# Transformer stack: convolution, attention, mixture-of-experts, hybrid and MLP layers, final norm

A Trainium2 kernel in Tile, and a series of changes to it. Each change is traced through the code, then its result is given.

The kernel records the engine instructions of its stages in a `Recorder`, orders them itself in `flush`, and gives each tile outside the constant pool a place such as one of the large or general slots, each place being its own tag with `bufs=1`. Most weights are loaded by DMA into raw tiles, split by ScalarE and VectorE into a high and a low half, and multiplied on TensorE with three products per pair in `mm3`. The first `flush` covers the convolution, feed-forward, windowed attention and mixture-of-experts stages; an `If` then handles experts with more than 128 rows, and a second `run` covers two hybrid and MLP layers and the final norm. The activations `xT` and the memory keys and values in `m2` sit in a constant pool, and Tile derives all semaphores from the tile accesses and frees a tile's slot once all its accessors are done.

## The inputs

The reference program's inputs, by name, type and shape:

~~~text
x: float32 [1, 256, 1024]
mem: float32 [1, 256, 1024]
mem_norm_g: float32 [1024]
w_mem_kv: float32 [1024, 512]
mem_k_norm_g: float32 [64]
cv_attn_norm_g: float32 [1, 1024]
cv_w_in: float32 [1, 1024, 1792]
cv_b_glu: float32 [1, 1536]
cv_dw_w: float32 [1, 31, 768]
cv_dw_b: float32 [1, 768]
cv_ln_g: float32 [1, 768]
cv_ln_b: float32 [1, 768]
cv_memq_norm_g: float32 [1, 64]
cv_w_out: float32 [1, 1024, 1024]
cv_ffn_norm_g: float32 [1, 1024]
cv_w_gate: float32 [1, 1024, 2816]
cv_w_up: float32 [1, 1024, 2816]
cv_w_down: float32 [1, 2816, 1024]
sw_attn_norm_g: float32 [1, 1024]
sw_w_in: float32 [1, 1024, 1536]
sw_q_norm_g: float32 [1, 64]
sw_k_norm_g: float32 [1, 64]
sw_sinks: float32 [1, 12]
sw_memq_norm_g: float32 [1, 64]
sw_w_out: float32 [1, 1024, 1024]
sw_ffn_norm_g: float32 [1, 1024]
sw_router: float32 [1, 1024, 8]
sw_we_gate: float32 [1, 8, 1024, 3584]
sw_we_up: float32 [1, 8, 1024, 3584]
sw_we_down: float32 [1, 8, 3584, 1024]
mem_2: float32 [1, 256, 1024]
norm_mix_2: float32 [2, 1024]
w_in_2: float32 [2, 1024, 5632]
w_proj_a_2: float32 [2, 128, 1024]
w_proj_b_2: float32 [2, 384, 1024]
w_proj_m_2: float32 [2, 256, 1024]
w_out_2: float32 [2, 1024, 1024]
norm_mem_2: float32 [2, 1024]
w_mem_kv_2: float32 [2, 1024, 512]
norm_mlp_2: float32 [2, 1024]
w_up_2: float32 [2, 1024, 4096]
w_down_2: float32 [2, 4096, 1024]
norm_final_2: float32 [1024]
~~~

## The kernel

This version passes the check below. Parts that the changes do not touch are left out, as marked.

~~~python
import heapq
from bisect import insort
from contextlib import ExitStack
import numpy as np
import concourse.bass as bass
import concourse.tile as tile
from concourse import mybir
F32 = mybir.dt.float32
F32R = mybir.dt.float32r
I32 = mybir.dt.int32
AF = mybir.ActivationFunctionType
OP = mybir.AluOpType
AX = mybir.AxisListType
PSUM = bass.MemoryType.PSUM
S = 256
D = 1024
KT = D // 128
HD = 64
NE = 8
FE = 3584
FD = 2816
FM = 4096
CC = 768
CW = 31
BIG = 1000.0
RMS_EPS = 1e-6
LN_EPS = 1e-5
SWA_PAIRS = ((0, 3), (1, 4), (2, 5), (6, 9), (7, 10), (8, 11))
PE_TAPS = 13
TAP_BIAS = 0
LATE = True
ATT_BIAS = 0
EARLY = 6
AHEAD = 1
LOAD_SHIFT = 0
Q_BIAS = 0
MEM1_BIAS = 15e3
MEM_AT = 2, 114
GATHER_AT = 2
MEM_BIAS = (0, 0)
LOAD_FIRST = 1e9
SPLIT_LEAD = 10e3
N_LARGE = 34
N_GEN = 20
N_RAW = 30
RAW_LEAST = 8
N_HALF = 16
MARGIN = 2
SWA_ORDER = (1, 0, 2)
SWA_MEM_FIRST = False
N_SMALL = 20
WINDOW = 128
TICK = 10240 / 3
TAIL = 0.0
SLOT_LAG = 150.0
def _ws(w):
    n = w.shape[1] // 256
    return w.reshape(-1, 128, n, 2, 128).transpose(2, 1, 3, 0, 4)
def _n256(w):
    return w.reshape(2, 4, 128, 256).transpose(2, 0, 1, 3)
def _nat(w):
    n = w.shape[1] // 512
    return w.reshape(2, 2, 2, 128, n, 512).transpose(4, 0, 3, 1, 2, 5)
def _dn(w):
    return w.reshape(-1, 2, 1, 128, w.shape[1]).transpose(0, 3, 1, 2, 4)
def _tT(x):
    return x.T.reshape(4, 2, 128, S).transpose(0, 2, 1, 3)
def _col(v):
    return v.reshape(-1, 128).T
def _pairs_cols():
    return np.concatenate([np.arange(h * HD, (h + 1) * HD) for p in SWA_PAIRS for h in p])
PCOLS = {}
# ... lines 73 to 107 left out
    def mask(ok):
        q0 = ok(p, j)
        b0 = ok(p + 128, j)
        b1 = ok(p + 128, j + 128)
        return np.concatenate([q0, b0, b1], 1)
# ... lines 113 to 125 left out
    def add(n, a):
        nonlocal at
        a = np.ascontiguousarray(a, dtype=f)
        cols[n] = (at, a.shape[1])
        out.append(a)
        at += a.shape[1]
# ... lines 132 to 147 left out
CONSTS, CCOLS, ALIBI = _consts()
def layout(i):
# ... lines 150 to 173 left out
    W = i["w_in_2"]
# ... lines 175 to 190 left out
class Op:
    __slots__ = ("eng", "fn", "args", "kw", "dur", "lat", "deps", "users", "left", "ready", "prio", "tiles", "end", "gate", "tail", "load", "seq", "done", "work")
class Lane:
    def __init__(self, rec, eng, real):
        self.rec, self.eng, self.real = rec, eng, real
    def __getattr__(self, name):
        fn = getattr(self.real, name)
        def call(*args, **kw):
            self.rec.add(self.eng, name, fn, args, kw)
        return call
class Places:
    def __init__(self, name, n, pool, form):
        self.name, self.pool, self.form = name, pool, form
        self.free = [0.0] * n
    def best(self):
        t, i = min(((v, i) for i, v in enumerate(self.free) if v is not None), default=(None, None))
        return None if i is None else (t, self, i)
class Kind:
    def __init__(self, *places):
        self.places = places
        self.tiles, self.first, self.held = [], 0, []
    def best(self, now):
        got = None
        for p in self.places:
            q = p.best()
            if q is not None and q[0] <= now:
                return q
            if q is not None and (got is None or q[0] < got[0]):
                got = q
        return got
class Tile:
    __slots__ = ("kind", "index", "shape", "dtype", "left", "end", "slot", "at", "start", "last", "live", "gone")
    def make(self):
        p, i = self.slot
        self.at = p.pool.tile(list(self.shape), self.dtype, name=f"{p.name}{i}", tag=f"{p.name}{i}", bufs=1)
class View:
    __slots__ = ("tile", "path", "form")
    def __init__(self, tile_, path, form):
        self.tile, self.path, self.form = tile_, path, form
    def __getitem__(self, key):
        return View(self.tile, self.path + (("__getitem__", (key,), {}),), self.form[key])
    def rearrange(self, *a, **k):
        return View(self.tile, self.path + (("rearrange", a, k),), self.form.rearrange(*a, **k))
    def bitcast(self, *a):
        return View(self.tile, self.path + (("bitcast", a, {}),), self.form.bitcast(*a))
    def to_broadcast(self, *a):
        return View(self.tile, self.path + (("to_broadcast", a, {}),), self.form.to_broadcast(*a))
# ... lines 238 to 242 left out
    def place(self):
        ap = self.tile.at
        for name, a, k in self.path:
            ap = getattr(ap, name)(*a, **k)
        return ap
class Recorder:
    def __init__(self, tc):
        self.tc = tc
        nc = tc.nc
        self.tensor, self.vector = Lane(self, "PE", nc.tensor), Lane(self, "DVE", nc.vector)
        self.scalar, self.sync = Lane(self, "ACT", nc.scalar), Lane(self, "SP", nc.sync)
        self.ops, self.access, self.kinds = [], {}, {}
        self.free = {}
        self.clock = 0.0
        self.bias = 0
        self.shift = 0
        self.tick = [0, 0.0, 0.0]
        self.total = 0
# ... lines 261 to 276 left out
    def region(ap):
        if isinstance(ap, View):
            key, row = ap.tile, ap.form.ap[0][0]
        else:
            key = ap.tensor.name if hasattr(ap.tensor, "tag_meta") else None
            if key is None:
                return None
            row = ap.ap[0][0]
        if ap.space == PSUM:
            return key, (0, 128, 0, 1 << 30)
        p0, f0 = divmod(ap.offset, row) if row else (0, ap.offset)
        return key, (p0, p0 + ap.ap[0][1], f0, f0 + 1 + sum((c - 1) * st for st, c in ap.ap[1:]))
    @staticmethod
    def cost(eng, name, outs, ins, kw):
        def n(ap):
            r = 1
            for _, c in ap.ap[1:]:
                r *= c
            return r
# ... lines 296 to 306 left out
        w = max(n(a) for a in outs[:1] + ins[:1])
        ps = any(a.space == PSUM for a in outs[:1] + ins)
        if eng == "ACT":
            vec = sum(1 for k in ("scale", "bias", "accum_out") if hasattr(kw.get(k), "ap"))
            return 0.833 * w + (51 if ps else 93) + 93 * vec, 0.0
        vec = sum(1 for a in ins[1:] if n(a) == 1 and name in ("tensor_scalar", "scalar_tensor_tensor"))
        fast = name in ("tensor_scalar", "tensor_copy", "memset") and not ps
        return (0.52 if fast else 1.04) * w + 66 + 62 * vec, 0.0
    def add(self, eng, name, fn, args, kw):
        aps = [a for a in args if hasattr(a, "ap")] + [v for k, v in kw.items() if hasattr(v, "ap") and k != "accum_out"]
        outs, ins = aps[:1], aps[1:]
        if hasattr(kw.get("accum_out"), "ap"):
            outs = outs + [kw["accum_out"]]
        op = Op()
        op.eng, op.fn, op.args, op.kw = eng, fn, args, kw
        if eng == "ACT" and name == "dma_start":
            op.eng = "SPA"
        op.dur, op.lat = self.cost(eng, name, outs, ins, kw)
# ... lines 325 to 331 left out
        op.done = False
        op.load = self.bias + self.shift
        for write, group in ((False, ins), (True, outs)):
            for ap in group:
                got = self.region(ap)
                if got is None:
                    continue
                key, r = got
                if isinstance(key, Tile) and key not in op.tiles:
                    key.left += 1
                    op.tiles.append(key)
# ... lines 343 to 346 left out
                for o, q, w in self.access.get(key, ()):
                    hit = r[0] < q[1] and q[0] < r[1] and r[2] < q[3] and q[2] < r[3]
                    if hit and (write or w) and o is not op:
                        op.deps.add(o)
                    if not (write and hit and r[0] <= q[0] and q[1] <= r[1] and r[2] <= q[2] and q[3] <= r[3]):
                        keep.append((o, q, w))
                keep.append((op, r, write))
                self.access[key] = keep
        self.ops.append(op)
    def stream(self, t, op):
# ... lines 357 to 366 left out
        return t
    def hold(self, aps):
        for ap in aps:
            ap.tile.left += 1
            ap.tile.last = 1 << 60
    def release(self, aps):
        for ap in aps:
            self.drop(ap.tile, 0.0)
    def drop(self, t, end):
        t.left -= 1
        t.end = max(t.end, end)
        if t.left == 0:
            t.gone = True
            p, i = t.slot
            p.free[i] = t.end + SLOT_LAG
            t.kind.held.remove(t)
            self.moved += 1
    def flush(self, aside=False):
        before = dict(self.free)
        ops, self.ops = self.ops, []
        if not ops:
            return
        self.issue(ops)
        if aside:
            self.free = before
            top = max(before.values())
            for op in ops:
                op.end = min(op.end, top)
            for c in self.kinds.values():
                for p in c.places:
                    p.free = [v if v is None else min(v, top) for v in p.free]
                for t in c.tiles:
                    t.end = min(t.end, top)
    def fits(self, t):
# ... lines 401 to 404 left out
        if k is raw:
# ... lines 406 to 408 left out
            at = min(self.front, t.last)
            need = self.need[at - self.base:t.last - self.base + 1].copy()
            for o in gen.held:
                if o.start > at:
                    need[:o.start - at] += 1
            wide = max(sum(1 for o in gen.held if o.slot[0] is large), int(need.max()) - N_GEN)
            used = len(raw.held) + max(len(half.held), N_HALF)
            return used + skipped + 1 + wide + MARGIN <= N_LARGE
        n = sum(len(p.free) for p in k.places)
        if k is half:
# ... lines 419 to 421 left out
        if k is gen:
            n -= loads
            if len(gen.held) >= n:
                return False
        ahead = sum(1 for o in k.held if o.index > t.index)
        for i in range(t.index - 1, k.first - 1, -1):
            o = k.tiles[i]
            if o.slot is None:
                if o.live + ahead + 1 > n:
                    return False
            elif not o.gone:
                ahead += 1
        return True
# ... lines 435 to 474 left out
        def push(op):
            for t in op.gate:
                if t.slot is None and t.index >= t.kind.first + WINDOW:
                    far.setdefault(t.kind, []).append(op)
                    return
            insort(lanes[op.eng], (op.prio, id(op), op))
            dirty.add(op.eng)
# ... lines 482 to 566 left out
class Net:
    def __init__(self, ctx, tc, a, out):
        self.tc, self.a, self.out = tc, a, out
        self.ctx = ctx
        pool = lambda n, b, **k: ctx.enter_context(tc.tile_pool(name=n, bufs=b, **k))
# ... lines 572 to 575 left out
        form = self.const.tile([128, 1024], F32, name="form")
# ... lines 577 to 580 left out
        nc.kinds["bank"] = Kind(Places("bank", 8, bank, bank.tile([128, 512], F32, name="form", tag="bank0")))
        self.ct = self.const.tile([128, CONSTS.shape[1]], F32, name="ct")
        self.pt = self.const.tile([128, sum(n for _, n in PCOLS.values())], F32, name="pt")
        self.xT = [self.const.tile([128, 2, S], F32, name=f"xT{k}") for k in range(4)]
        small = CCOLS["ident"][0]
        def rest():
            for k in range(1, 4):
                nc.sync.dma_start(self.xT[k], a["xT"][k])
# ... lines 589 to 596 left out
    def P(self, n, i=0, w=1):
        at = PCOLS[n][0] + i
        return self.pt[:, at:at + w]
    def C(self, n, i=0, w=None):
        at, full = CCOLS[n]
        return self.ct[:, at + i:at + i + (full if w is None else w)]
    def mm(self, name="mm"):
        return self.nc.tile("bank", [128, 512])
    def acc(self, name="acc"):
        return self.nc.tile("bank", [128, 512])
    def t(self, shape, dtype=F32, name="g"):
        return self.nc.tile("gen", shape, dtype)
    def sm(self, n, name="s"):
        return self.nc.tile("small", [128, n])
    def sm3(self, a, b, name="s"):
        return self.sm(a * b, name).rearrange("p (a b) -> p a b", a=a)
    def load(self, src, between=None):
        nc = self.nc
        nc.bias = -LOAD_FIRST - nc.shift * (1 - LOAD_SHIFT)
        parts = []
        for i in range(2):
            raw = nc.tile("raw", list(src.shape[:1] + src.shape[2:]))
            nc.sync.dma_start(raw, src[:, i])
            if between and i == 0:
                between()
            hi = nc.tile("half", raw.shape, F32R)
            lo = nc.tile("half", raw.shape, F32R)
            nc.bias = -SPLIT_LEAD
            nc.scalar.activation(hi, raw, AF.Copy)
            nc.vector.tensor_tensor(lo, raw, hi, op=OP.subtract)
            nc.bias = -LOAD_FIRST - nc.shift * (1 - LOAD_SHIFT)
            parts.append((hi, lo))
        nc.bias = 0
        return parts
    def early(self, ts, src):
        self.nc.bias = -LOAD_FIRST
        for k, t in enumerate(ts):
            self.nc.sync.dma_start(t, src[k])
        self.nc.bias = 0
    def load_raw(self, src):
        nc = self.nc
        nc.bias = -LOAD_FIRST - nc.shift * (1 - LOAD_SHIFT)
        parts = []
        for i in range(2):
            parts.append(nc.tile("raw", list(src.shape[:1] + src.shape[2:])))
            nc.sync.dma_start(parts[i], src[:, i])
        nc.bias = 0
        return parts
    def mm3(self, out, a, b, start, stop, skip=False):
        nc = self.nc
        nc.tensor.matmul(out, a[0], b[0], start=start, stop=False, skip_group_check=skip)
        nc.tensor.matmul(out, a[0], b[1], start=False, stop=False, skip_group_check=skip)
        nc.tensor.matmul(out, a[1], b[0], start=False, stop=stop, skip_group_check=skip)
    def ws(self, out, w, feed, ks=None):
        for i in range(2):
            hi, lo = w[i]
            kk = list(range(len(feed)) if ks is None else ks)
            for n, k in enumerate(kk):
                self.mm3(out[:, i * S:(i + 1) * S], (hi[:, k], lo[:, k]), feed[k], n == 0, n == len(kk) - 1)
    def nat(self, outs, feed, w, k0):
        for i, (hi, lo) in enumerate(w):
            nk = hi.shape[1]
            for j, o in enumerate(outs):
                js = slice(j * 128, (j + 1) * 128)
                for q in range(nk):
                    k = k0 + i * nk + q
                    f = feed[k]
                    self.mm3(o, (f[0][:, js], f[1][:, js]), (hi[:, q], lo[:, q]), k == 0, k == KT - 1)
    def n256(self, out, feed, w):
        for i, (hi, lo) in enumerate(w):
            for j in range(2):
                js = slice(j * 128, (j + 1) * 128)
                for q in range(4):
                    k = 4 * i + q
                    f = feed[k]
                    self.mm3(out[:, j * 256:(j + 1) * 256], (f[0][:, js], f[1][:, js]), (hi[:, q], lo[:, q]),
                             k == 0 and j == 0, k == KT - 1, skip=True)
    def rsqrt(self, y, v, shape):
        nc = self.nc
        t = self.t(shape, F32, "nt") if shape[-1] > 64 else self.sm(shape[-1], "nt")
        nc.vector.tensor_scalar(y.bitcast(I32), v.bitcast(I32), 1, None, op0=OP.logical_shift_right)
        nc.vector.tensor_scalar(y.bitcast(I32), y.bitcast(I32), -1.0, float(0x5F3759DF), op0=OP.mult, op1=OP.add)
        for _ in range(3):
            nc.vector.tensor_tensor(t, y, y, op=OP.mult)
            nc.vector.scalar_tensor_tensor(t, t, -0.5, v, op0=OP.mult, op1=OP.mult)
            nc.vector.scalar_tensor_tensor(y, t, 1.5, y, op0=OP.add, op1=OP.mult)
# ... lines 683 to 732 left out
    def split(self, h, l, src, scale=None):
        nc = self.nc
        if scale is None:
            nc.scalar.activation(h, src, AF.Copy)
            nc.vector.tensor_tensor(l, src, h, op=OP.subtract)
        else:
            nc.scalar.activation(h, src, AF.Copy, scale=scale)
            nc.vector.scalar_tensor_tensor(l, src, scale, h, op0=OP.mult, op1=OP.subtract)
# ... lines 741 to 759 left out
    def head_norm(self, x, n):
        nc = self.nc
        sq = self.t([128, 512], F32, "hsq")
        xv = x.rearrange("p (h d) -> p h d", d=HD)
        nc.scalar.activation(sq[:, :n * HD], x, AF.Square)
        v = self.sm(8, "hv")
        y = self.sm(8, "hy")
        nc.vector.tensor_reduce(v[:, :n], sq[:, :n * HD].rearrange("p (h d) -> p h d", d=HD), axis=AX.X, op=OP.add)
        nc.vector.tensor_scalar(v[:, :n], v[:, :n], 1.0 / HD, RMS_EPS, op0=OP.mult, op1=OP.add)
        self.rsqrt(y[:, :n], v[:, :n], [128, n])
        nc.vector.tensor_tensor(xv, xv, y[:, :n, None].to_broadcast([128, n, HD]), op=OP.mult)
    def attend(self, groups, full, ot, sink=None):
        nc = self.nc
        W = 512 if full else 384
        spans = ((0, 256), (256, 256)) if full else ((0, 128), (128, 256))
        po = None
        for gi, heads in enumerate(groups):
# ... lines 777 to 780 left out
            for hi, h in enumerate(heads):
# ... lines 782 to 785 left out
                if full:
                    nc.vector.tensor_reduce(mx[:, hi, :2], p.rearrange("p (a b) -> p a b", a=2), axis=AX.X, op=OP.max)
                    sc.append((p, s))
                    continue
                sc.append((s, s))
                for j, (o, w) in enumerate(spans):
# ... lines 792 to 794 left out
            nm = self.sm(2, "nm")
            if sink is not None:
                nc.vector.tensor_scalar(nm, mx[:, n - 1, 0:2], sink(gi), -1.0, op0=OP.max, op1=OP.mult)
            else:
# ... lines 799 to 804 left out
            for hi in range(1, n):
                nc.vector.tensor_tensor(tot, tot, sm[:, hi, :], op=OP.add)
            if sink is not None:
                es = self.sm(2, "es")
                nc.scalar.activation(es, nm, AF.Exp, bias=sink(gi))
# ... lines 810 to 833 left out
    def outs(self, n):
        ts = [self.t([128, 2, S], F32R, "ot") for _ in range(n)]
        return [(t[:, 0], t[:, 1]) for t in ts]
    def mem_heads(self, qT, kT, v):
        hs = []
        for h in range(4):
            r = slice((h % 2) * 64, (h % 2) * 64 + 64)
            t = h // 2
            hs.append([dict(
                q=lambda j, r=r, t=t: qT[r, t, j * 128:(j + 1) * 128],
                k=lambda nb, r=r, t=t: kT[r, t, :nb * 128],
                v=lambda b, h=h: v[b][:, h * HD:(h + 1) * HD])])
        return hs
    def mem_first(self):
# ... lines 848 to 851 left out
        for k in range(KT):
            x = mT[k // 2][:, k % 2]
            nc.scalar.activation(x, x, AF.Copy, scale=self.P("mem_g", k))
        kn = [self.t([128, 512], F32, "mkn") for _ in range(2)]
        ps = [self.mm(), self.mm()]
        for u in range(2):
            w = self.load_raw(self.a["w_mkv"][0, u])
            for i in range(2):
                for j in range(2):
                    for q in range(2):
                        k = 4 * u + 2 * i + q
                        nc.tensor.matmul(ps[j], mT[k // 2][:, k % 2, j * 128:(j + 1) * 128], w[i][:, q],
                                         start=k == 0, stop=k == KT - 1)
        for j in range(2):
            nc.scalar.activation(kn[j], ps[j], AF.Copy, scale=rc[:, j:j + 1])
            self.head_norm(kn[j][:, :256], 4)
        self.mkT = self.t([128, 2, S], F32, "mkT")
# ... lines 869 to 872 left out
    def residual(self, w_src, feed, groups):
        nc = self.nc
        for mp in range(4):
            w = self.load(w_src[mp])
            p = self.acc("pres")
            last = groups[-1][-1]
            for ks in groups:
                for i in range(2):
                    for k in ks:
                        self.mm3(p[:, i * S:(i + 1) * S], (w[i][0][:, k], w[i][1][:, k]), feed[k],
                                 k == groups[0][0] and i == 0, k == last, skip=True)
            nc.vector.tensor_tensor(self.xT[mp], self.xT[mp], p.rearrange("p (a s) -> p a s", a=2), op=OP.add)
    def conv_layer(self):
# ... lines 886 to 890 left out
        U = [self.t([128, CW - 1 + S], F32, f"U{t}") for t in range(6)]
# ... lines 892 to 894 left out
        def taps(t):
            nc.bias = TAP_BIAS
            dt = [nc.tile("raw", [128, 8, 128]) for _ in range(2)]
# ... lines 898 to 901 left out
            for n, tap in enumerate(range(CW - PE_TAPS, CW)):
                dg = dt[n // 8][:, n % 8]
                nc.scalar.activation(dg, self.C("ident"), AF.Copy, scale=self.P("dw_w", t * CW + tap))
                nc.tensor.matmul(pd, dg, U[t][:, tap:tap + S], start=n == 0 and t % 2 == 0,
                                 stop=n == PE_TAPS - 1, skip_group_check=True)
            if t % 2:
# ... lines 908 to 910 left out
        for c in range(3):
            wa, wg = self.load(a["cv_in"][c]) if c else self.first, self.load(a["cv_in"][3 + c])
            pa, pg = self.mm(), self.mm()
            self.ws(pa, wa, f)
# ... lines 915 to 934 left out
        nc.shift = Q_BIAS
        wq = self.load(a["cv_qm"])
        qn = self.t([128, 2, 256], F32, "qn")
        p = self.mm()
        self.n256(p, f, wq)
        for j in range(2):
            nc.scalar.activation(qn[:, j, :], p[:, j * 256:(j + 1) * 256], AF.Copy, scale=rc[:, j:j + 1])
            self.head_norm(qn[:, j, :], 4)
        qT = self.t([128, 2, S], F32, "qmT")
# ... lines 944 to 949 left out
        for t in range(EARLY, 6):
            taps(t)
        if not LATE:
            mo = self.outs(2)
            self.attend(self.mem_heads(qT, self.mkT, self.mv), True, mo)
        self.fill(0)
        pm = self.mm("pm")[:, :S]
        for t in range(6):
            nc.tensor.matmul(pm, self.C("ones_ln"), cv[t // 2][:, t % 2], start=t == 0, stop=t == 5)
        mean = self.t([128, S], F32, "mean")
        nc.scalar.activation(mean, pm, AF.Copy)
        pv = self.mm("pv")
        for t in range(3):
# ... lines 963 to 965 left out
            for i in range(2):
                for j in range(2):
                    nc.tensor.matmul(pv[:, j:j + 1], sq[:, i, j * 128:(j + 1) * 128], self.C("ones_ln", 0, 1),
                                     start=t == 0 and i == 0 and j == 0, stop=t == 2 and i == 1, skip_group_check=True)
        var = self.sm(2, "lvar")
        nc.vector.tensor_scalar(var, pv[:, 0:2], LN_EPS, None, op0=OP.add)
# ... lines 972 to 991 left out
    def ffn_layer(self):
# ... lines 993 to 1002 left out
        for u in range(n):
            wg, wu = self.load(a["cv_gate"][u]), self.load(a["cv_up"][u])
            pg, pu = self.mm(), self.mm()
            self.ws(pg, wg, f)
# ... lines 1007 to 1016 left out
            if prev:
                self.down(acc, self.load(a["cv_down"][u - 1]), *prev, u == 1, False)
            prev = hh, hl
        self.down(acc, self.load(a["cv_down"][n - 1]), *prev, False, True)
        for mp in range(4):
            nc.vector.tensor_tensor(self.xT[mp], self.xT[mp], acc[mp].rearrange("p (a s) -> p a s", a=2), op=OP.add)
    def down(self, acc, w, hh, hl, first, last):
        for m in range(8):
            ms = slice(m * 128, (m + 1) * 128)
            for i, (wh, wl) in enumerate(w):
                self.mm3(acc[m // 2][:, (m % 2) * S:(m % 2 + 1) * S], (wh[:, 0, ms], wl[:, 0, ms]),
                         (hh[:, i], hl[:, i]), first and i == 0 and m % 2 == 0, last and i == 1, skip=True)
    def swa_layer(self):
        nc, a = self.nc, self.a
# ... lines 1031 to 1033 left out
        for c in SWA_ORDER:
            ps = [self.mm(), self.mm()]
            for u in range(2):
                w = self.load(a["sw_in"][c, u])
                self.nat(ps, f, w, 4 * u)
            for j in range(2):
                nc.scalar.activation(pr[c][j], ps[j], AF.Copy, scale=rc[:, j:j + 1])
                if c < 2:
                    self.head_norm(pr[c][j], 8)
# ... lines 1043 to 1055 left out
        if SWA_MEM_FIRST:
            self.attend(self.mem_heads(mT, self.mkT, self.mv), True, ot[6:])
        self.fill(1)
        bias = {}
        for h in range(12):
# ... lines 1061 to 1073 left out
        self.attend(gs, False, ot[:6], sink=lambda g: self.P("sinks", order[g]))
        if not SWA_MEM_FIRST:
            self.attend(self.mem_heads(mT, self.mkT, self.mv), True, ot[6:])
        self.residual(a["sw_out"], ot, ([6, 7], [0, 1, 2, 3], [4, 5]) if SWA_MEM_FIRST else ([0, 1], [2, 3], [4, 5], [6, 7]))
    def route(self):
# ... lines 1079 to 1121 left out
        self.most = self.const.tile([1, 1], I32, name="mosti")
# ... lines 1123 to 1131 left out
        nc.vector.reciprocal(gsum, gsum)
        nc.vector.tensor_tensor(self.gate, lg, gsum[:, :, None].to_broadcast([128, 2, NE]), op=OP.mult)
        self.xn = [[[self.t([128, 512], F32R, "xn") for c in range(2)] for part in range(2)] for j in range(2)]
        for j in range(2):
            for c in range(2):
                p = self.mm("pxn")
                for i in range(4):
                    k = 4 * c + i
                    nc.tensor.transpose(p[:, i * 128:(i + 1) * 128], xg[k // 2][:, k % 2, j * 128:(j + 1) * 128],
                                        self.C("ident"))
                self.split(self.xn[j][0][c], self.xn[j][1][c], p, scale=rc[:, j:j + 1])
    def onehot(self, e, base):
        nc = self.nc
        both = [self.t([128, 2, 128], F32R, "onehot") for j in range(2)]
        for j in range(2):
            for i in range(2):
                at = self.pos[:, j, e + i:e + i + 1]
                if base:
                    nc.vector.tensor_scalar(both[j][:, i], self.C("slot"), base, at, op0=OP.add, op1=OP.is_equal)
                else:
                    nc.vector.tensor_scalar(both[j][:, i], self.C("slot"), at, None, op0=OP.is_equal)
        return both
    def gather(self, oh):
        nc = self.nc
        G = [[[], []], [[], []]]
        for part in range(2):
            for c in range(4):
                if c % 2 == 0:
                    g = [self.t([128, 4, 128], F32R, "G") for _ in range(2)]
                p = self.acc("pga")
                for i in range(2):
                    at = (2 * c + i) % 4 * 128
                    for j in range(2):
                        nc.tensor.matmul(p[:, i * S:(i + 1) * S], self.xn[j][part][c // 2][:, at:at + 128],
                                         oh[j].rearrange("p a b -> p (a b)"), start=j == 0, stop=j == 1)
                for x in range(2):
                    q = 2 * (c % 2)
                    nc.scalar.activation(g[x][:, q:q + 2], p.rearrange("p (i x s) -> p i x s", i=2, x=2)[:, :, x], AF.Copy)
                    G[x][part] += [g[x][:, q], g[x][:, q + 1]]
        return G
    def scatter(self, oh, e, y):
        nc = self.nc
        pt = self.acc("pmt")
        for j in range(2):
            nc.tensor.transpose(pt[:, j * 128:(j + 1) * 128], oh[j].bitcast(F32), self.C("ident"))
        for j in range(2):
            nc.tensor.matmul(pt[:, 256:257], oh[j].bitcast(F32), self.gate[:, j, e:e + 1], start=j == 0, stop=j == 1)
        pT = self.t([128, S], F32R, "ohT")
        nc.scalar.activation(pT, pt[:, :S], AF.Copy)
        gs = self.sm(1, "gs")
        nc.vector.tensor_copy(gs, pt[:, 256:257])
        for mp in range(4):
            if mp % 2 == 0:
                yh = self.t([128, 512], F32R, "yh")
                yl = self.t([128, 512], F32R, "yl")
                self.split(yh, yl, y[mp // 2], scale=gs)
            p = self.acc("psc")
            for i in range(2):
                cs = slice((2 * (mp % 2) + i) * 128, (2 * (mp % 2) + i + 1) * 128)
                nc.tensor.matmul(p[:, i * S:(i + 1) * S], yh[:, cs], pT, start=True, stop=False)
                nc.tensor.matmul(p[:, i * S:(i + 1) * S], yl[:, cs], pT, start=False, stop=True)
            nc.vector.tensor_tensor(self.xT[mp], self.xT[mp], p.rearrange("p (a s) -> p a s", a=2), op=OP.add)
    def moe(self):
        self.route()
        self.experts()
        self.ahead = [self.load(self.a["c0_qk"][0, u]) for u in range(AHEAD)]
        routed = [t for j in self.xn for p in j for t in p] + [self.pos, self.gate]
        self.nc.hold(routed)
        self.nc.hold([t for w in self.ahead for p in w for t in p])
        self.nc.flush()
        most = self.tc.nc.values_load(self.most[0:1, 0:1], min_val=0, max_val=S)
        with self.tc.If(most > 128):
            self.experts(128.0)
            self.nc.flush(aside=True)
        self.nc.release(routed)
    def experts(self, base=0.0):
        nc, a = self.nc, self.a
        nf = FE // 512
        steps = [(e, c) for e in range(NE) for c in range(nf)]
        oh, G, Y, H, T = {}, {}, {}, {}, {}
        def prepare(e):
            both = self.onehot(e, base)
            got = self.gather(both)
            for i in range(2):
                oh[e + i] = [both[j][:, i] for j in range(2)]
                G[e + i] = got[i]
        def proj(name, e, c):
            Gh, Gl = G[e]
            p = self.mm()
            for u in range(2):
                for h, (wh, wl) in enumerate(self.load(a[name][e, c, u])):
                    for i in range(2):
                        k = 4 * u + 2 * h + i
                        self.mm3(p, (Gh[k], Gl[k]), (wh[:, i], wl[:, i]), k == 0, k == KT - 1)
            return p
        def turn(e, c):
            g = H.pop((e, c))
            pt = self.acc("pht")
            for i in range(4):
                nc.tensor.transpose(pt[:, i * 128:(i + 1) * 128], g[:, i * 128:(i + 1) * 128], self.C("ident"))
            hh = self.t([128, 4, 128], F32R, "ehh")
            hl = self.t([128, 4, 128], F32R, "ehl")
            self.split(hh.rearrange("p a b -> p (a b)"), hl.rearrange("p a b -> p (a b)"), pt)
            T[e, c] = hh, hl
        def down(e, c):
            hh, hl = T.pop((e, c))
            if c == 0:
                Y[e] = [self.acc("y0"), self.acc("y1")]
            for u in range(2):
                for i, (wh, wl) in enumerate(self.load(a["e_down"][e, 2 * c + u])):
                    k = 2 * u + i
                    for n in range(2):
                        ns = slice(n * 512, (n + 1) * 512)
                        self.mm3(Y[e][n], (hh[:, k], hl[:, k]), (wh[:, 0, ns], wl[:, 0, ns]), c == 0 and k == 0,
                                 c == nf - 1 and k == 3)
            if c == nf - 1:
                self.scatter(oh[e], e, Y[e])
        prepare(0)
        if not base:
            self.fill(2)
        for n, (e, c) in enumerate(steps):
            if not base:
                self.fill(100 + n)
            pg = proj("e_gate", e, c)
            if n:
                turn(*steps[n - 1])
            pu = proj("e_up", e, c)
            g = self.t([128, 512], F32, "eg")
            nc.scalar.activation(g, pg, AF.Silu)
            nc.vector.tensor_tensor(g, pu, g, op=OP.mult)
            H[e, c] = g
            if n:
                down(*steps[n - 1])
            if c == GATHER_AT and e % 2 and e + 1 < NE:
                prepare(e + 1)
        turn(*steps[-1])
        down(*steps[-1])
    def fill(self, at):
        for l in range(2):
            if MEM_AT[l] == at:
                self.nc.shift = MEM_BIAS[l]
                self.mem_second(l)
                self.nc.shift = 0
    def mem_second(self, l):
        nc, a = self.nc, self.a
        mT = [self.t([128, 2, S], F32, f"m2T{k}") for k in range(4)]
        self.early(mT, a["mem2T"])
        rc = self.rstd(mT)
        rb = self.bcast(rc)
        for k in range(KT):
            x = mT[k // 2][:, k % 2]
            nc.scalar.activation(x, x, AF.Copy, scale=self.P("memn_g", l * 8 + k))
        kT = self.const.tile([128, 2, S], F32, name=f"m2k{l}")
        v = self.const.tile([128, 2, 256], F32, name=f"m2v{l}")
# ... lines 1286 to 1288 left out
            for k in range(KT):
                nc.tensor.matmul(p[:, i * S:(i + 1) * S], w[i][:, k], mT[k // 2][:, k % 2], start=k == 0, stop=k == KT - 1)
        nc.vector.tensor_tensor(kT, p.rearrange("p (a s) -> p a s", a=2), rb[:, None, :].to_broadcast([128, 2, S]),
                                op=OP.mult)
        w = self.load_raw(a[f"c{l}_mv"])
        p = self.mm()
        for k in range(KT):
            for j in range(2):
                nc.tensor.matmul(p[:, j * 256:(j + 1) * 256], mT[k // 2][:, k % 2, j * 128:(j + 1) * 128],
                                 w[k // 4][:, k % 4], start=k == 0 and j == 0, stop=k == KT - 1,
                                 skip_group_check=True)
        for j in range(2):
            nc.scalar.activation(v[:, j], p[:, j * 256:(j + 1) * 256], AF.Copy, scale=rc[:, j:j + 1])
        self.m2[l] = ((kT, [v[:, j] for j in range(2)]))
    def hybrid(self, l):
        nc, a = self.nc, self.a
        f = self.feed(self.xT, "mix_g", l * 8)
        rc = self.rstd(self.xT)
        rb = self.bcast(rc)
        rbb = rb[:, None, :].to_broadcast([128, 2, S])
        qkT = [self.t([128, 2, S], F32, "qkT") for _ in range(6)]
        for c in range(3):
            ps = [self.mm(), self.mm()]
            for u in range(2):
                if self.ahead:
                    w = self.ahead.pop(0)
                    self.nat(ps, f, w, 4 * u)
                    nc.release([t for p in w for t in p])
                    continue
                w = self.load(a[f"c{l}_qk"][c, u])
                self.nat(ps, f, w, 4 * u)
            z = [self.t([128, 512], F32, f"z{j}") for j in range(2)]
            for j in range(2):
                nc.scalar.activation(z[j], ps[j], AF.Copy, scale=rc[:, j:j + 1])
                zr = z[j].rearrange("p (h d) -> p h d", d=HD)
                t1 = self.t([128, 8, 16], F32, "rt1")
                t2 = self.t([128, 8, 16], F32, "rt2")
                cos = self.C("cos", j * 16, 16)[:, None, :].to_broadcast([128, 8, 16])
                sn = self.C("sin", j * 16, 16)
                nc.vector.tensor_tensor(t1, zr[:, :, 0:16], cos, op=OP.mult)
                nc.vector.tensor_tensor(t2[:, :, 0:8], zr[:, :, 8:16], sn[:, None, 0:8].to_broadcast([128, 8, 8]),
                                        op=OP.mult)
                nc.vector.tensor_tensor(t2[:, :, 8:16], zr[:, :, 0:8], sn[:, None, 8:16].to_broadcast([128, 8, 8]),
                                        op=OP.mult)
                nc.vector.tensor_tensor(zr[:, :, 0:16], t1, t2, op=OP.add)
            for half in range(2):
                t0 = 4 * c + 2 * half
                self.transposes(qkT[t0 // 2].rearrange("p t s -> p (t s)"),
                                [z[j][:, (2 * half + t) * 128:(2 * half + t + 1) * 128] for t in range(2)
                                 for j in range(2)], scale=0.125 if t0 < 6 else None, eng="act" if half else "dve")
        va = [self.t([128, 512], F32, "va") for _ in range(2)]
        vb = self.t([128, 2, 256], F32, "vb")
        ps = [self.mm(), self.mm()]
        for u in range(2):
            w = self.load(a[f"c{l}_v0"][0, u])
            self.nat(ps, f, w, 4 * u)
        for j in range(2):
            nc.scalar.activation(va[j], ps[j], AF.Copy, scale=rc[:, j:j + 1])
        w = self.load(a[f"c{l}_v1"])
        p = self.mm()
        self.n256(p, f, w)
        for j in range(2):
            nc.scalar.activation(vb[:, j], p[:, j * 256:(j + 1) * 256], AF.Copy, scale=rc[:, j:j + 1])
        w = self.load(a[f"c{l}_qm"][0])
        p = self.mm()
        self.ws(p, w, f)
        qmT = self.t([128, 2, S], F32, "qmT")
        nc.vector.scalar_tensor_tensor(qmT, p.rearrange("p (a s) -> p a s", a=2), 0.125, rbb, op0=OP.mult, op1=OP.mult)
        def head(h, m):
            r = slice((h % 2) * 64, (h % 2) * 64 + 64)
            t = h // 2
            return dict(q=lambda j: qkT[t // 2][r, t % 2, j * 128:(j + 1) * 128],
                        k=lambda nb: qkT[3 + t // 2][r, t % 2, :nb * 128],
                        v=lambda b: va[b][:, h * HD:(h + 1) * HD] if h < 8 else vb[:, b, (h - 8) * HD:(h - 7) * HD], mask=self.C("mask", m * 384, 384))
# ... lines 1363 to 1368 left out
        for c in range(12):
            w = self.load(a[f"c{l}_g"][c])
            p = self.mm()
            self.ws(p, w, f)
# ... lines 1373 to 1377 left out
        for mp in range(4):
            w = self.load(a[f"c{l}_p"][mp])
            pp = []
            for ks in ([0], [1, 2, 3], [4, 5]):
# ... lines 1382 to 1396 left out
    def mlp(self, l):
# ... lines 1398 to 1405 left out
        for u in range(n):
            w = self.load(a[f"c{l}_up"][u])
            p = self.mm()
            self.ws(p, w, f)
# ... lines 1410 to 1416 left out
            if prev:
                self.down(acc, self.load(a[f"c{l}_dn"][u - 1]), *prev, u == 1, False)
            prev = hh, hl
        self.down(acc, self.load(a[f"c{l}_dn"][n - 1]), *prev, False, True)
        for mp in range(4):
            nc.vector.tensor_tensor(self.xT[mp], self.xT[mp], acc[mp].rearrange("p (a s) -> p a s", a=2), op=OP.add)
    def final(self):
        nc = self.nc
        r = self.rstd(self.xT, 3)
        for k in range(KT):
            x = self.xT[k // 2][:, k % 2]
            nc.scalar.activation(x, x, AF.Copy, scale=self.P("fin_g", k))
        rb = self.bcast(r, False)
        for x in self.xT:
            nc.vector.tensor_tensor(x, x, rb[:, None, :].to_broadcast([128, 2, S]), op=OP.mult)
        self.store()
    def store(self):
        for k in range(4):
            self.nc.sync.dma_start(self.out[k], self.xT[k])
def body(tc, a, out, stop=None):
    with ExitStack() as ctx:
        net = Net(ctx, tc, a, out)
        stages = [("conv", net.conv_layer), ("ffn", net.ffn_layer), ("swa", net.swa_layer), ("moe", net.moe)]
        for l in range(2):
            stages += [(f"h{l}", lambda l=l: net.hybrid(l)), (f"c{l}", lambda l=l: net.mlp(l))]
        stages.append(("final", net.final))
        def run(stages):
            for name, f in stages:
                f()
                if name == stop:
                    net.store()
                    net.nc.flush()
                    return False
            net.nc.flush()
            return True
        if run(stages[:4]):
            run(stages[4:])
def kernel(**inputs):
    import concourse.bacc as bacc
    from concourse.bass_utils import run_bass_kernel_spmd
    arrays = layout(inputs)
    nc = bacc.Bacc("TRN2", target_bir_lowering=False, num_devices=1)
    a = {k: nc.dram_tensor(k, v.shape, mybir.dt.from_np(v.dtype), kind="ExternalInput").ap() for k, v in arrays.items()}
    out = nc.dram_tensor("outT", (4, 128, 2, S), F32, kind="ExternalOutput").ap()
    with tile.TileContext(nc) as tc:
        body(tc, a, out)
    r = run_bass_kernel_spmd(nc, [arrays], core_ids=[0])
    o = np.asarray(r.results[0]["outT"])
    return np.ascontiguousarray(o.transpose(0, 2, 1, 3).reshape(D, S).T).reshape(1, S, D)
~~~

## The check

Each version is built for the chip and then run in the instruction-level simulator with its race detector on. The run must end, and the outputs must be finite and agree with the reference within bounds. A version can fail by a data race (a PSUM bank conflict among them), a semaphore race, a deadlock, NaN or inf, wrong values, a read of memory that it has not written, or a refusal by the build. The simulator fills memory that was never written with NaN and refuses most reads of bytes that still belong to an earlier tile. Tile gives a tile its slot at its first write; tiles of one tag take their slots in the order in which the code first writes them, while other ready work may be reordered; a deadlock over slots is found when the kernel is built.

## Change 1, to the kernel above

~~~diff
--- before.py
+++ after.py
@@ -31,11 +31,11 @@
 LATE = True
 ATT_BIAS = 0
 EARLY = 6
-AHEAD = 1
 LOAD_SHIFT = 0
 Q_BIAS = 0
 MEM1_BIAS = 15e3
-MEM_AT = 2, 114
+MEM2 = 14
+MEM_AT = (2, 3)
 GATHER_AT = 2
 MEM_BIAS = (0, 0)
 LOAD_FIRST = 1e9
@@ -1153,21 +1153,18 @@
         return both
     def gather(self, oh):
         nc = self.nc
-        G = [[[], []], [[], []]]
+        G = [[], []]
         for part in range(2):
             for c in range(4):
-                if c % 2 == 0:
-                    g = [self.t([128, 4, 128], F32R, "G") for _ in range(2)]
+                g = self.t([128, 2, S], F32R, "G")
                 p = self.acc("pga")
                 for i in range(2):
                     at = (2 * c + i) % 4 * 128
                     for j in range(2):
                         nc.tensor.matmul(p[:, i * S:(i + 1) * S], self.xn[j][part][c // 2][:, at:at + 128],
                                          oh[j].rearrange("p a b -> p (a b)"), start=j == 0, stop=j == 1)
-                for x in range(2):
-                    q = 2 * (c % 2)
-                    nc.scalar.activation(g[x][:, q:q + 2], p.rearrange("p (i x s) -> p i x s", i=2, x=2)[:, :, x], AF.Copy)
-                    G[x][part] += [g[x][:, q], g[x][:, q + 1]]
+                nc.scalar.activation(g.rearrange("p a b -> p (a b)"), p, AF.Copy)
+                G[part] += [g[:, 0], g[:, 1]]
         return G
     def scatter(self, oh, e, y):
         nc = self.nc
@@ -1194,10 +1191,8 @@
     def moe(self):
         self.route()
         self.experts()
-        self.ahead = [self.load(self.a["c0_qk"][0, u]) for u in range(AHEAD)]
         routed = [t for j in self.xn for p in j for t in p] + [self.pos, self.gate]
         self.nc.hold(routed)
-        self.nc.hold([t for w in self.ahead for p in w for t in p])
         self.nc.flush()
         most = self.tc.nc.values_load(self.most[0:1, 0:1], min_val=0, max_val=S)
         with self.tc.If(most > 128):
@@ -1214,7 +1209,7 @@
             got = self.gather(both)
             for i in range(2):
                 oh[e + i] = [both[j][:, i] for j in range(2)]
-                G[e + i] = got[i]
+                G[e + i] = [[g[:, i * 128:(i + 1) * 128] for g in part] for part in got]
         def proj(name, e, c):
             Gh, Gl = G[e]
             p = self.mm()
@@ -1250,8 +1245,8 @@
         if not base:
             self.fill(2)
         for n, (e, c) in enumerate(steps):
-            if not base:
-                self.fill(100 + n)
+            if n == MEM2 and not base:
+                self.fill(3)
             pg = proj("e_gate", e, c)
             if n:
                 turn(*steps[n - 1])
@@ -1310,11 +1305,6 @@
         for c in range(3):
             ps = [self.mm(), self.mm()]
             for u in range(2):
-                if self.ahead:
-                    w = self.ahead.pop(0)
-                    self.nat(ps, f, w, 4 * u)
-                    nc.release([t for p in w for t in p])
-                    continue
                 w = self.load(a[f"c{l}_qk"][c, u])
                 self.nat(ps, f, w, 4 * u)
             z = [self.t([128, 512], F32, f"z{j}") for j in range(2)]
@@ -1450,7 +1440,8 @@
             net.nc.flush()
             return True
         if run(stages[:4]):
-            run(stages[4:])
+            with tc.block():
+                run(stages[4:])
 def kernel(**inputs):
     import concourse.bacc as bacc
     from concourse.bass_utils import run_bass_kernel_spmd
~~~

The change drops the `c0_qk` load ahead of the `If`, stores each expert pair's gathered rows in shared `G` tiles, fixes the second `mem_second` at `MEM2`, and runs the last stages in `tc.block()`. Two things are to be checked: whether `G` tiles living until the pair's second expert finishes still leave slots for `prepare`, and whether no tile holding a slot needed inside the block is released only there.

`gather` makes 2 parts x 4 values of `c`, 8 `G` tiles per pair, and each lives until the second expert's last `proj`. `prepare(e + 1)` runs at `c == GATHER_AT` of an odd expert, so 16 are then live. With 8 `xn`, 4 `onehot`, one `eg` and `ehh`, `ehl` that makes 31 general tiles, 11 above `N_GEN` 20. With `wide` 11, `used + skipped + 1 + wide + MARGIN <= N_LARGE` admits a `used` of 20: 16 halves and 4 raws. One load takes 4 halves and 2 raws, so loads and `prepare` both advance. `fill(3)` at step 14 follows the older pair's last `proj`, at step 13.

The block is scheduled as one unit, and a tile's release waits for all its accessors. `self.nc.release(routed)` ends the only hold before the block opens, and every `c0_qk` load is now recorded inside it. What the block reads from earlier, `xT`, `ct`, `pt` and `m2`, lies in `self.const` under names of its own. Every rotating tag is therefore free when the block starts.

Verdict: it passes the check.

Result: the version passed the check.

## Change 2, on top of change 1

~~~diff
--- before.py
+++ after.py
@@ -40,8 +40,8 @@
 MEM_BIAS = (0, 0)
 LOAD_FIRST = 1e9
 SPLIT_LEAD = 10e3
-N_LARGE = 34
-N_GEN = 20
+N_LARGE = 33
+N_GEN = 22
 N_RAW = 30
 RAW_LEAST = 8
 N_HALF = 16
~~~

The change takes one place from the large set, `N_LARGE` 33, and adds two to the general set, `N_GEN` 22. Two things are to be checked: whether `fits` can still place every `raw`, `half` and overflowing `gen` tile with one large place fewer, including inside the `If`, and whether the resized pools together stay within the SBUF bytes of a partition.

`fits` admits a raw tile when `used + skipped + 1 + wide + MARGIN <= N_LARGE`, and `wide` is at least `int(need.max()) - N_GEN`. Where the overflow decides, `used` plus the need may now reach 33 - 3 + 22 = 52, against 51. Without overflow `used` may reach 30, which is 16 halves and 14 raws, above `RAW_LEAST = 8`. General tiles have 55 places in both sets together, against 54. In `experts`, inside the `If` too, 16 `G`, 8 held `xn`, 4 `onehot`, one `eg` and `ehh`, `ehl` make 31: 9 overflow, and `used` may be 21. One load's 4 halves and 2 raws fit.

`make` gives each place its own tag with `bufs=1`. A raw or half tile has up to 1,024 fp32 per partition, 4 KiB; general tiles such as `[128, 2, S]` have up to 512, 2 KiB. The sets took 34 x 4 + 20 x 2 = 176 KiB and now take 33 x 4 + 22 x 2 = 176 KiB. No tile's first or last accessor moves across `tc.block()`.

Verdict: it passes the check.

Result: the version passed the check.

## Change 3, to the kernel above

~~~diff
--- before.py
+++ after.py
@@ -40,8 +40,8 @@
 MEM_BIAS = (0, 0)
 LOAD_FIRST = 1e9
 SPLIT_LEAD = 10e3
-N_LARGE = 34
-N_GEN = 20
+N_LARGE = 33
+N_GEN = 22
 N_RAW = 30
 RAW_LEAST = 8
 N_HALF = 16
@@ -1153,21 +1153,18 @@
         return both
     def gather(self, oh):
         nc = self.nc
-        G = [[[], []], [[], []]]
+        G = [[], []]
         for part in range(2):
             for c in range(4):
-                if c % 2 == 0:
-                    g = [self.t([128, 4, 128], F32R, "G") for _ in range(2)]
+                g = self.t([128, 2, S], F32R, "G")
                 p = self.acc("pga")
                 for i in range(2):
                     at = (2 * c + i) % 4 * 128
                     for j in range(2):
                         nc.tensor.matmul(p[:, i * S:(i + 1) * S], self.xn[j][part][c // 2][:, at:at + 128],
                                          oh[j].rearrange("p a b -> p (a b)"), start=j == 0, stop=j == 1)
-                for x in range(2):
-                    q = 2 * (c % 2)
-                    nc.scalar.activation(g[x][:, q:q + 2], p.rearrange("p (i x s) -> p i x s", i=2, x=2)[:, :, x], AF.Copy)
-                    G[x][part] += [g[x][:, q], g[x][:, q + 1]]
+                nc.scalar.activation(g.rearrange("p a b -> p (a b)"), p, AF.Copy)
+                G[part] += [g[:, 0], g[:, 1]]
         return G
     def scatter(self, oh, e, y):
         nc = self.nc
@@ -1214,7 +1211,7 @@
             got = self.gather(both)
             for i in range(2):
                 oh[e + i] = [both[j][:, i] for j in range(2)]
-                G[e + i] = got[i]
+                G[e + i] = [[g[:, i * 128:(i + 1) * 128] for g in part] for part in got]
         def proj(name, e, c):
             Gh, Gl = G[e]
             p = self.mm()
~~~

The change stores the gathered rows of two experts side by side in shared `G` tiles, sliced per expert, and sets `N_LARGE` to 33 and `N_GEN` to 22. Two things are to be checked: whether slots suffice for two pairs' `G` tiles beside `xn` and the held `self.ahead` tiles, and whether each slice `g[:, i * 128:(i + 1) * 128]` holds expert `e + i`'s columns in `k` order.

Each `prepare` makes 8 `G` tiles, and 16 are live from `c == GATHER_AT` of an odd expert to its last `proj`. With 8 `xn`, 4 `onehot`, one `eg` and `ehh`, `ehl` the general tiles number 31; 22 places leave 9 in the large set. `fits` then admits a `used` of 33 - 1 - 9 - 2 = 21. The 4 halves of `self.ahead` count inside the 16 of `N_HALF`, so 12 remain for loads that take 4 each. `nc.hold` keeps those 4 places from the `If`; they are written before it and last read after it, in the same outer scope, so their releases follow the last matmul and the slots pass on. The sets take 33 x 4 + 22 x 2 = 176 KiB, the same as 34 x 4 + 20 x 2.

The matmul into `p[:, i * S:(i + 1) * S]` handles block k = 2c + i, with expert e in columns 0-127 and e + 1 in 128-255. One activation copies all 512 columns, and `G[part] += [g[:, 0], g[:, 1]]` appends k = 0 to 7 in order. The slice per `i` selects expert e + i.

Verdict: it passes the check.

Result: the version passed the check.

## Change 4, on top of change 3

~~~diff
--- before.py
+++ after.py
@@ -1447,7 +1447,8 @@
             net.nc.flush()
             return True
         if run(stages[:4]):
-            run(stages[4:])
+            with tc.block():
+                run(stages[4:])
 def kernel(**inputs):
     import concourse.bacc as bacc
     from concourse.bass_utils import run_bass_kernel_spmd
~~~

The change runs the stages after the mixture-of-experts layer inside `tc.block()`, with the shared `G` tiles and resized pools kept. Two things are to be checked: whether the `self.ahead` tiles, written before the `If` and last read in the block, free their slots in time for later tiles of the same tags there, and whether `xT` and `m2` reads inside the block wait for writes made before it.

`AHEAD = 1` makes one load of two parts, 4 half tiles of 4 KiB in large places, written before the `If` and kept by `nc.hold`. Their last readers are the matmuls of `self.nat(ps, f, w, 4 * u)` in `hybrid`, now inside `tc.block()`. After `nc.release` and the last matmul, `drop` sets `p.free[i] = t.end + SLOT_LAG`. The 29 further loads of that layer ask for 174 raw and half tiles from 33 large places, and `best` takes the earliest-freed place, so the four come round. `make` then requests the same tag with `bufs=1`.

Tile releases an outer tile after all its accessors, and the block counts as one unit: the release stands behind the block's end. The new raw, `hi` or `lo` tile needs the single slot, its holder waits for the block to end, and the block cannot end before that tile's DMA, activation or subtraction is placed. The circle is closed.

`xT` and `m2` lie in `self.const`, take no rotating slot, and are ordered by Tile's access history. The build stops on the large tags.

Verdict: it deadlocks.

Result: the version deadlocked.

~~~text
DeadlockException: Deadlock detected!
Tile large11_24261 (needed by I-24262, InstActivation from kernel.py::566) is waiting for a slot of tag 'large11' (without tag= or offset=, a tile's tag is its name) of pool 'sb' (bufs=1); all of that tag's slots are held by large11_14581.
Tile large18_24258 (needed by I-24259, InstTensorTensor from kernel.py::566) is waiting for a slot of tag 'large18' (without tag= or offset=, a tile's tag is its name) of pool 'sb' (bufs=1); all of that tag's slots are held by large18_14587.
Tile large10_24282 (needed by I-24283, InstDMACopy from kernel.py::566) is waiting for a slot of tag 'large10' (without tag= or offset=, a tile's tag is its name) of pool 'sb' (bufs=1); all of that tag's slots are held by large10_14591.
[cut]
~~~

## Change 5, to the kernel above

~~~diff
--- before.py
+++ after.py
@@ -1450,7 +1450,8 @@
             net.nc.flush()
             return True
         if run(stages[:4]):
-            run(stages[4:])
+            with tc.block():
+                run(stages[4:])
 def kernel(**inputs):
     import concourse.bacc as bacc
     from concourse.bass_utils import run_bass_kernel_spmd
~~~

The change wraps the second `run` call, which records and flushes the hybrid, MLP and final stages, in `tc.block()`. Two things are to be checked: whether the slots of the `self.ahead` tiles, loaded outside the block and released in `hybrid`, can pass to tiles first written later in that block, and whether slots of the `routed` tiles are free before the block's tiles take them.

`self.ahead` holds one `c0_qk` load, two pairs of `hi` and `lo`, 4 half tiles in large places. They are written before the `If`, and `hybrid` reads them in its first pass, `c` = 0 and `u` = 0, which is now recorded and flushed under `tc.block()`. The recorder treats a place as free once `nc.release` and the last matmul bring `t.left` to 0. Later loads in the block, 29 in that hybrid layer with 6 tiles each, cycle through 34 large places, so the same tags are requested again with `bufs=1`.

Tile's release of an outer tile depends on every accessor, and here that includes the whole block, which is scheduled as a unit. One slot, one holder: a later raw or half tile waits for the holder's release, the release waits for the block's end, and the end waits for that tile's writer. Nothing can move.

The `routed` tiles do not add to this. Their last readers are in `experts`, the `If` included, and `self.nc.release(routed)` precedes the block, so those slots are free on entry. Slot allocation deadlocks on the `self.ahead` places.

Verdict: it deadlocks.

Result: the version deadlocked.

~~~text
DeadlockException: Deadlock detected!
Tile large21_24330 (needed by I-24331, InstActivation from kernel.py::566) is waiting for a slot of tag 'large21' (without tag= or offset=, a tile's tag is its name) of pool 'sb' (bufs=1); all of that tag's slots are held by large21_14619.
Tile large10_24336 (needed by I-24337, InstDMACopy from kernel.py::566) is waiting for a slot of tag 'large10' (without tag= or offset=, a tile's tag is its name) of pool 'sb' (bufs=1); all of that tag's slots are held by large10_14613.
If the tiles on a line above must be live at the same time, raise bufs= for their tag or give some of them another tag.
  line 1462, in kernel: with tile.TileContext(nc) as tc:
~~~
